# A change to a kernel

A Trainium2 kernel in raw Bass. Each change is traced through the code before it is run; then its result is given, and at the end why.

## The inputs

From the reference program:

~~~python
D_MODEL = 1024
BATCH = 1
SEQ = 256
DEPTH = 2
MLSTM_INNER = 2 * D_MODEL
MLSTM_HEADS = 4
MLSTM_HEAD_DIM = MLSTM_INNER // MLSTM_HEADS
MLSTM_CONV = 4
QKV_BLOCK = 4
MLSTM_CHUNK = 128
S5_GROUP = 16
S5_GROUPS = D_MODEL // S5_GROUP
S5_STATE = 64
S5_CHUNK = 128
DT_MIN = 0.001
DT_MAX = 0.1
D_FF = 2816
N_EXPERTS = 8
TOP_K = 2
N_EVEN = (DEPTH + 1) // 2
N_ODD = DEPTH // 2
DEEPNORM_ALPHA = (2 * DEPTH) ** 0.25
DEEPNORM_BETA = (8 * DEPTH) ** -0.25
LN_EPS = 1e-5
GRID_W = 64
CTX_LEN = 256
N_MIXERS = 3
EPS = 1e-6
ROPE_BASE = 10000.0
Q_BLOCK = 128
N_MOD = 6
MLA_HEADS = 8
MLA_NOPE = 128
MLA_ROPE = 64
MLA_V = 128
MLA_Q_RANK = 384
MLA_KV_RANK = 256
HG_HEADS = 8
HG_DK = D_MODEL // HG_HEADS
HG_DV = D_MODEL // HG_HEADS
HG_CHUNK = 64
DF_HEADS = 8
DF_DQK = D_MODEL // (2 * DF_HEADS)
DF_DV = 2 * DF_DQK
D_FF_2 = -(-(8 * D_MODEL) // (3 * 256)) * 256
N_MLA = (DEPTH + N_MIXERS - 1) // N_MIXERS
N_HG = (DEPTH + N_MIXERS - 2) // N_MIXERS
N_DF = DEPTH // N_MIXERS
def setup_inputs(seed=0):
    out = dict(first_inputs(seed))
    for name, value in second_inputs(seed + 1).items():
        if name != "x":
            out[name + "_2"] = value
    return out
def setup_inputs(seed=0):
    import zlib
    import numpy as np
    out = dict(_drawn_inputs(seed))
    spreads = {}
    factors = {'ada_b': 3.279,
     'ln_mix_g': 2.729,
     'ln_mix_b': 2.83,
     'ln_ffn_g': 2.924,
     'ln_ffn_b': 2.824,
     'mlstm_conv_b': 6.962,
     'mlstm_norm_w': 8.0,
     'mlstm_skip': 8.0,
     's5_lambda_re': 64.0,
     's5_lambda_im': 40.512,
     's5_b_re': 64.0,
     's5_b_im': 64.0,
     's5_c_re': 46.016,
     's5_c_im': 64.0,
     's5_log_dt': 55.424,
     's5_b_glu': 6.132,
     'norm1_w_2': 7.053,
     'norm2_w_2': 6.452,
     'mla_q_norm_w_2': 8.0,
     'mla_kv_norm_w_2': 8.0,
     'mla_qn_w_2': 8.0,
     'mla_qr_w_2': 8.0,
     'mla_kn_w_2': 8.0,
     'mla_kr_w_2': 8.0,
     'hg_o_norm_w_2': 27.082}
    for name, (base, spread) in spreads.items():
        noise = np.random.default_rng([zlib.crc32(name.encode()), seed]).standard_normal(out[name].shape)
        drawn = base * np.exp(spread * noise) if base else spread * noise
        out[name] = jnp.asarray(drawn.astype(out[name].dtype))
    for name, factor in factors.items():
        out[name] = (out[name] * factor).astype(out[name].dtype)
    return out
~~~

## The kernel

This version passes the check below. Parts that the changes do not touch are left out, as marked.

~~~python
from contextlib import ExitStack
import numpy as np
import concourse.bass as bass
from concourse import mybir
P = 128
F32 = mybir.dt.float32
ALU = mybir.AluOpType
ACT = mybir.ActivationFunctionType
AX = mybir.AxisListType
D = 1024
T = 256
DC = D // P
# ... lines 13 to 18 left out
DH = DI // NH
HC = DH // P
CONV = 4
FF = 2816
FC = FF // P
FSTEPS = FC // 2
NE = 8
SLOTS = 96
# ... lines 27 to 30 left out
AH = 8
# ... lines 32 to 34 left out
RING = 6
SLOT = 2048
NB = 4
# ... lines 38 to 40 left out
def shape_constants():
    p = np.arange(P)
    parts = {}
    def put(name, a):
        full = np.zeros((P, a.shape[1]), np.float32)
# ... lines 46 to 56 left out
    put("before", np.tile((np.arange(NE)[None] < np.arange(NE)[:, None]).reshape(1, -1), (P, 1)))
# ... lines 58 to 79 left out
    where, at = {}, 0
# ... lines 81 to 97 left out
def expert_tiles():
    order, late = [], None
# ... lines 100 to 143 left out
TILES = [("ada_a", 12), ("m_in", 16), ("ada_b", 36), ("m_out", 8), ("ffn0", 3 * FSTEPS), ("ada_c", 48), ("glu", 8),
         ("moe", 3 * FSTEPS * NE), ("mla_in", 3), ("mla_uq", 3), ("mla_ukv", 2), ("mla_o", 4),
         ("ffn2", 34), ("hg_z", 8), ("hg_q", 4), ("hg_i", 4), ("hg_g", 4), ("hg_o", 4),
         ("ffn3", 3 * FSTEPS)]
JOBS = [("params", 5), ("xT", 4), ("m_fold", 4), ("m_in", 16), ("m_qk", 16), ("m_fsel", 1),
        ("m_v", 8), ("m_cT", 1), ("m_rows", NH), ("m_head", 4 * NH),
# ... lines 150 to 156 stand in the diff
    _, cols = shape_constants()
    tile_of, job_of = reserve(TILES), reserve(JOBS)
    with ExitStack() as ctx:
        signals = {}
        def S(name):
            if name not in signals:
                signals[name] = ctx.enter_context(nc.semaphore(name))
            return signals[name]
        def sb(name, shape, scope=ctx):
            return scope.enter_context(nc.sbuf_tensor(name, shape, F32))
        loaded = [S(f"slot_loaded{i}") for i in range(RING)]
        tile_begun = S("tile_begun")
        bank_full = [S(f"bank_full{i}") for i in range(NB)]
        bank_out = [S(f"bank_out{i}") for i in range(NB)]
        psum = ctx.enter_context(nc.psum_tensor("psum", [P, 8, BANK], F32))
        ring = sb("ring", [P, RING, SLOT])
# ... lines 173 to 176 left out
        mod = sb("mod", [P, 4, 48, 2])
# ... lines 178 to 193 left out
        def val(base, it, inc):
            return base if it is None else it * inc + base
        more_loads = {tile_of["moe"] + n: 3 if two_experts(q) else 1
                      for n, (kind, q, _) in enumerate(EXPERT_TILES) if kind == "gate_up"}
        def wait_tile(pe, t, it=None, per=0):
            more = sum(n for m, n in more_loads.items() if m <= t and m % RING == t % RING)
            pe.wait_ge(loaded[t % RING], val(16 * (t // RING + 1 + more), it, 16 * (per // RING)))
        def wait_free(pe, j, it=None, per=0):
            if it is not None or j // NB > 0:
                pe.wait_ge(bank_out[j % NB], val(j // NB, it, per // NB))
        def wait_full(eng, j, it=None, per=0):
            eng.wait_ge(bank_full[j % NB], val(j // NB + 1, it, per // NB))
        def full(ins, j):
            ins.then_inc(bank_full[j % NB], 1)
        def out_of(ins, j):
            ins.then_inc(bank_out[j % NB], 1)
        def wait_out(eng, j, it=None, per=0):
            eng.wait_ge(bank_out[j % NB], val(j // NB + 1, it, per // NB))
        def bank(j):
            return psum[:, j % NB, :]
        def repeat(eng, n, g, body):
            whole = n // g
            if whole >= 2:
                with eng.Fori(0, whole) as it:
                    for j in range(g):
                        body(it, j)
                rest = whole * g
            else:
                rest = 0
            for j in range(rest, n):
                body(None, j)
        def after_two(eng, n, g, body):
            whole = (n - 2) // g
# ... lines 227 to 271 left out
        act_in = sb("act_in", [P, DC, T])
# ... lines 273 to 275 left out
        work = ExitStack()
# ... lines 277 to 283 left out
        order_ = sb("order", [P, 2, P], first)
# ... lines 285 to 306 left out
        work = ExitStack()
# ... lines 308 to 331 left out
        work = ExitStack()
# ... lines 333 to 357 left out
        T2 = 2 * T
        a2 = sb("a2", [P, DC, T2], second)
        ctxT = sb("ctxT", [P, DC, T], second)
        norm_gain = sb("norm_gain", [P, DC, 2], second)
        halves = (xT, ctxT)
        work = ExitStack()
# ... lines 364 to 377 left out
        oT = a2
# ... lines 379 to 381 left out
        mla_job = {key: job_of["mla_seq"] + n for n, key in enumerate(MLA_SEQ)}
# ... lines 383 to 385 left out
        def item_of(m):
            kind, h, n = MLA_ITEMS[m]
            rows = ROPE if kind in ("qr", "kr") else P
            weight = {"cq": "mla_q_norm_w_2", "ckv": "mla_kv_norm_w_2", "kr": "mla_kr_w_2", "qn": "mla_qn_w_2",
                      "qr": "mla_qr_w_2", "kn": "mla_kn_w_2"}[kind]
            slots = {"cq": (0, 1, 2), "ckv": (0, 1), "kr": (2,)}.get(kind, (m % 3,))
# ... lines 392 to 400 stand in the diff
        itok = sb("itok", [P, 4, D], work)
        ework2 = sb("ework2", [P, 2, AH, T], work)
        lbs = sb("lbs", [P, 3, 16], work)
        work.close()
        rms_sq_hg = itok.rearrange("p a d -> p (a d)").rearrange("p (c t) -> p c t", t=T2)
        ework = a2.rearrange("p c t -> p (c t)").rearrange("p (k h t) -> p k h t", k=2, h=AH)
        qb, qf = ework2[:, 0], ework2[:, 1]
        ek = ctxT
        qh, gsil = act_in, act_in
        inverse_o = small[:, 8:24]
        state = kf
        N_LEV = len(LEVELS) + 2
        def span(tensor, offset, dims):
            return bass.AP(tensor, offset, [[tensor.shape[1] * tensor.shape[2] * tensor.shape[3], P]] + dims)
        def queries(h, a, b):
            at = h * T + a * P
            return span(ework2, at, [[2 * b, P // (2 * b)], [AH * T + b, 2], [1, b]])
        def att_blocks(g, cross):
            s, t = (1, 0) if cross else (0, 0)
            at = s * AH * T2 + 2 * g * T2 + T + t
            return span(lf, at, [[T2, 2], [(-1 if cross else 1) * AH * T2 + P, 2], [1, P]])
# ... lines 422 to 432 left out
        def _(sp):
            def load(t, width, shape, src, it=None, per=0):
                if it is not None or t >= RING:
                    sp.wait_ge(tile_begun, val(t - RING + 2, it, per))
                dst = ring[:, t % RING, 0:width]
                for pattern, dims in shape:
                    dst = dst.rearrange(pattern, **dims)
                sp.dma_start(dst, src).then_inc(loaded[t % RING], 16)
# ... lines 441 to 446 left out
            def ada(t0, mat, n0, tiles):
                def body(it, j):
                    s = step_of(it, j // 2, 3)
                    load_cols(t0 + j, mat, s * BANK + n0, BANK, k0=4 * (j % 2), kc=4, it=it, per=6)
# ... lines 451 to 455 left out
            def ffn(t0, gate, up, down, steps=FSTEPS):
# ... lines 457 to 462 left out
                def body(it, j):
                    s = step_of(it, j, 2)
                    t = t0 + 2 + 3 * j
                    pair(t, s + 1, it)
                    load_rows(t + 2, down, s * 256, it=it, per=6)
                repeat(sp, steps - 1, 2, body)
                load_rows(t0 + 3 * steps - 1, down, (steps - 1) * 256)
            def stage_prep():
                sp.dma_start(cst[:], const[:, 0:cst.shape[1]]).then_inc(S("params_in"), 16)
                sp.wait_ge(S("prow_zero"), 1)
                for dst, src in prow_dmas:
                    sp.dma_start(dst, src).then_inc(S("params_in"), 16)
# ... lines 475 to 482 left out
            def stage_mlstm():
                t0 = tile_of["m_in"]
# ... lines 485 to 488 left out
                t0 = tile_of["m_out"]
# ... lines 490 to 494 left out
            def stage_s5():
# ... lines 496 to 499 left out
                t0, glu = tile_of["glu"], w["s5_w_glu"][0]
# ... lines 501 to 503 left out
            def stage_moe():
                w13, down = w["moe_w13"][0], w["moe_w2"][0]
                def gate_up_part(t, dst, q, i, g0, n):
                    e, c = chunk_at(q, g0)
                    src = w13[e, 2 * i * P:2 * (i + 1) * P].rearrange("(k p) (u n) -> p k u n", p=P, u=2)
                    for u in range(2):
                        sp.dma_start(dst[:, :, u, g0 * P:(g0 + n) * P], src[:, :, u, c * P:(c + n) * P]
                                     ).then_inc(loaded[t % RING], 16)
                for n, (kind, q, i) in enumerate(EXPERT_TILES):
# ... lines 513 to 517 left out
                    sp.wait_ge(tile_begun, t - RING + 2)
                    dst = ring[:, t % RING].rearrange("p (k u n) -> p k u n", k=2, u=2)
# ... lines 520 to 539 left out
            def stage_ffn2():
                t0 = tile_of["ffn2"]
                def body(it, j):
                    s = step_of(it, j, 3)
                    load_cols(t0 + 2 * j, w["ffn_w1_2"][0], s * 256, 256, it=it, per=6)
                    load_cols(t0 + 2 * j + 1, w["ffn_w3_2"][0], s * 256, 256, it=it, per=6)
# ... lines 546 to 552 left out
                    load_cols(tile_of["hg_z"] + i, mat, D + 256 * i, 256)
                for i in range(4):
                    load_cols(tile_of["hg_q"] + i, mat, 256 * i, 256)
                for i in range(4):
                    load_cols(tile_of["hg_i"] + i, mat, 3 * D + 256 * i, 256)
# ... lines 558 to 582 left out
        def _(pe):
# ... lines 584 to 683 left out
                def down(t, i, last_step=False):
                    wait_tile(pe, t)
                    wait_out(pe, step_job(name, i) + 1)
                    for n in range(DC):
                        for k in range(2):
                            last = pe.matmul(psum[:, NB + n // 2, (n % 2) * T:(n % 2 + 1) * T],
                                             ring[:, t % RING, k * D + n * P:k * D + (n + 1) * P],
                                             hid[:, i % 2, k], start=i == 0 and k == 0 and n % 2 == 0,
                                             stop=last_step and k == 1,
                                             skip_group_check=True)
                            if n == 0 and k == 0:
                                last.then_inc(tile_begun, 1)
                        if last_step and n % 2:
                            last.then_inc(S(f"{name}_sum"), 1)
                    if not last_step:
                        last.then_inc(S(f"{name}_down"), 1)
# ... lines 700 to 902 left out
            def stage_moe():
# ... lines 904 to 949 left out
                    def gate_up(t, q, i):
                        wait_tile(pe, t)
                        tile = ring[:, t % RING].rearrange("p (k u n) -> p k u n", k=2, u=2)
                        for r in range(3):
                            for k in range(2):
                                for g in range(4):
                                    at = chunk_at(q, g)[0] * SLOTS + 32 * r
                                    last = pe.matmul(psum[32 * g:32 * g + 32, r, 0:2 * P].rearrange("p (u n) -> p u n", u=2),
                                                     xe[:, 2 * i + k, at:at + 32], tile[:, k, :, g * P:(g + 1) * P],
                                                     start=i == 0 and k == 0, stop=i == 3 and k == 1, skip_group_check=True)
                                    if (r, k, g) == (0, 0, 0):
                                        last.then_inc(tile_begun, 1)
                            if i == 3:
                                last.then_inc(S("moe_round_full"), 1)
# ... lines 964 to 968 left out
                    def down(t, q, i):
                        wait_tile(pe, t)
                        pe.wait_ge(S("moe_hidden_turned"), q + 1)
                        for g in (2 * i, 2 * i + 1):
                            e, c = chunk_at(q, g)
                            if c == 0:
                                pe.wait_ge(*((S("moe_y_out"), e) if e else (S("scatterT_out"), 4)))
                            for r in range(3):
                                for b in range(4):
                                    a = (g % 2) * D + b * T
                                    last = pe.matmul(psum[32 * b:32 * b + 32, DOWN + r // 2, (r % 2) * T:(r % 2 + 1) * T],
                                                     q_hidT[:, q % 2, r, 32 * g:32 * g + 32], ring[:, t % RING, a:a + T],
                                                     start=c == 0 and r != 1, stop=c == FC - 1, skip_group_check=True)
                                    if (g % 2, r, b) == (0, 0, 0):
                                        last.then_inc(tile_begun, 1)
                            if c == FC - 1:
                                last.then_inc(S("moe_y_full"), 1)
# ... lines 986 to 1017 left out
                def all_tokens():
# ... lines 1019 to 1033 left out
                    for n, (kind, q, i) in enumerate(EXPERT_TILES):
                        t = tile_of["moe"] + n
                        wait_tile(pe, t)
                        if kind == "gate_up":
# ... lines 1038 to 1040 left out
                            for k in range(2):
                                for u in range(2):
                                    for g in range(4):
# ... lines 1044 to 1046 left out
                                        if (k, u, g) == (0, 0, 0):
                                            last.then_inc(tile_begun, 1)
                            if i == 3:
                                last.then_inc(S("all_full"), 1)
                        else:
                            pe.wait_ge(S("all_hidden"), q + 1)
                            for k in range(2):
                                for m in range(DC):
                                    last = pe.matmul(psum[:, NB + m // 2, (m % 2) * T:(m % 2 + 1) * T],
                                                     ring[:, t % RING, k * D + m * P:k * D + (m + 1) * P],
                                                     all_hid[:, q % 2, 2 * i + k], start=False, stop=False,
                                                     skip_group_check=True)
                                    if k == 0 and m == 0:
                                        last.then_inc(tile_begun, 1)
# ... lines 1061 to 1072 left out
            def mm_wide(j, t, col0, rows, src, kc, width, first, before=None):
                wait_free(pe, j)
                for k in range(kc):
                    if before is not None:
                        before(k)
                    at = k * width + col0
                    last = pe.matmul(bank(j)[0:rows], ring[:, t % RING, at:at + rows], src(k), start=k == 0, stop=k == kc - 1)
                    if first and k == 0:
                        last.then_inc(tile_begun, 1)
                full(last, j)
            def rms2(i, src, n=4, between=None):
# ... lines 1084 to 1091 left out
            def both_ready(i):
                def wait(k):
                    pe.wait_ge(S("a2_lat_ready"), 8 * i + k + 1)
                    pe.wait_ge(S("a2_ctx_ready"), 8 * i + k + 1)
                return wait
            def stage_mla():
                rms2(0, rms_sq)
                for key in MLA_SEQ:
# ... lines 1100 to 1110 left out
                    name, h, n, rows, dst, weight, slots = item_of(m)
# ... lines 1112 to 1144 left out
                for kind, h, k in ATTN_SEQ:
# ... lines 1146 to 1162 left out
                    else:
# ... lines 1164 to 1169 left out
                        for s in range(2):
                            last = pe.matmul(psum[:, HEAD_OUT, T:T2], vtok[:, 2 + s, h * P:(h + 1) * P], probTs[h % 2][:, 4 + s],
# ... lines 1172 to 1174 left out
                for i in range(8):
                    t = tile_of["mla_o"] + i // 2
                    if i % 2 == 0:
                        wait_tile(pe, t)
# ... lines 1179 to 1217 stand in the diff
                    t = tile_of["hg_z"] + i // 2
                    if i % 2 == 0:
                        wait_tile(pe, t)
                    mm_wide(job_of["hg_z"] + i, t, P * (i % 2), P, lambda k: a2[:, k], DC, 256, i % 2 == 0,
                            both_ready(2) if i == 0 else None)
                for i in range(4):
                    mm_pair(tile_of["hg_q"] + i, job_of["hg_q"] + i, lambda k: a2[:, k, 0:T])
                def values(i):
                    t, j = tile_of["hg_i"] + i // 2, job_of["hg_i"] + i
# ... lines 1227 to 1229 left out
                    for a in range(2):
                        tok = (2 * (i % 2) + a) * P
                        for k in range(DC):
                            last = pe.matmul(bank(j)[:, a * T:(a + 1) * T], a2[:, k, tok:tok + P],
                                             ring[:, t % RING, k * 256:(k + 1) * 256], start=k == 0, stop=k == DC - 1)
                            if i % 2 == 0 and a == 0 and k == 0:
                                last.then_inc(tile_begun, 1)
# ... lines 1237 to 1239 left out
                def level(lev):
                    pe.wait_ge(S("ek_ready"), lev + 1)
                    if lev == 0:
                        wait_out(pe, job_of["hg_q"] + 3)
# ... lines 1244 to 1271 left out
                wait_out(pe, job_of["hg_i"] + 7)
# ... lines 1273 to 1286 left out
                for h in range(AH):
# ... lines 1288 to 1291 left out
                    for d in range(2):
                        last = pe.matmul(o, state[:, d, h, T:T + P], (qf, qb)[d][:, h], start=False, stop=d == 1,
                                         skip_group_check=True)
# ... lines 1295 to 1316 left out
            def stage_ffn3():
                rms2(3, rms_sq3, 2)
                ffn("ffn3", FSTEPS, lambda k: pe.wait_ge(S("a2_lat_ready"), 24 + k + 1))
# ... lines 1320 to 1336 left out
        def _(act):
# ... lines 1338 to 1353 left out
            def silu_steps(name, steps, between=None, before_last=None):
                sil = ffn_bufs[name][1]
                def body(it, i):
                    j = step_job(name, i)
                    wait_full(act, j, it, 4)
                    if it is not None or i >= 2:
                        wait_out(act, step_job(name, i - 2) + 1, it, 4)
                    out_of(act.activation(sil[:, i % 2].rearrange("p a t -> p (a t)"), bank(j), ACT.Silu), j)
# ... lines 1362 to 1495 left out
            def stage_moe():
# ... lines 1497 to 1502 left out
                def few_tokens():
                    for g in range(16):
                        act.wait_ge(S("gathered"), g + 1)
                        act.activation(xe[:, g // 2, (g % 2) * 4 * SLOTS:(g % 2 + 1) * 4 * SLOTS],
                                       psum[:, g % 4, 0:4 * SLOTS], ACT.Copy).then_inc(S("gathered_out"), 1)
# ... lines 1508 to 1532 left out
                    for q in range(QUADS):
                        for r in range(3):
                            act.wait_ge(S("moe_round_full"), 3 * q + r + 1)
                            act.activation(q_sil[:, r], psum[:, r, 0:P], ACT.Silu).then_inc(S("moe_silu"), 1)
# ... lines 1537 to 1542 left out
                def all_tokens():
                    for q in range(QUADS):
                        act.wait_ge(S("all_full"), q + 1)
                        act.activation(all_sil, psum[:, 0:4, 0:T], ACT.Silu).then_inc(S("all_silu"), 1)
# ... lines 1547 to 1558 left out
            def rms2(i, dst, ready, halves_in, n=4):
# ... lines 1560 to 1567 left out
            def rms2_ctx(i, m, shift):
                for c in range(DC):
                    act.wait_ge(S("a2_ctx_scaled"), 4 * i + c // 2 + 1)
                    act.activation(a2[:, c, T:T2], a2[:, c, T:T2], ACT.Identity, bias=mod[:, m, shift + c, 1:2],
                                   scale=norm_gain[:, c, 1:2]).then_inc(S("a2_ctx_ready"), 1)
            def stage_mla():
                rms2(0, rms_sq, lambda c: act.wait_ge(S("x2_ready"), c // 2 + 1), (0,))
# ... lines 1575 to 1582 left out
                for kind, m, c in MLA_SEQ:
# ... lines 1584 to 1587 left out
                    elif kind == "P":
                        name, h, n, rows, dst, weight, slots = item_of(m)
# ... lines 1590 to 1593 left out
                        at = c if n > 1 else h
# ... lines 1595 to 1600 left out
                for kind, h, k in ATTN_SEQ:
                    if kind == "S":
                        act.wait_ge(S("max_ready"), 3 * h + k + 1)
                        for a in range(1 if k < 2 else 2):
                            n = T2 if k < 2 else T
                            at = 2 * k + a
                            last = act.activation(prob[:, h % 2, k, a * n:(a + 1) * n], score_bank(h, k)[:, a * n:(a + 1) * n],
                                                  ACT.Exp, bias=smax[:, h % 2, at:at + 1], scale=ATT_SCALE,
                                                  accum_out=smax[:, h % 2, 8 + at:9 + at])
                        last.then_inc(S("prob_exp"), 1)
                    elif kind == "T":
                        act.wait_ge(S("probT_full"), 3 * h + k + 1)
                        src = psum[:, P_TURNED]
                        if k < 2:
                            dst, src = probTs[h % 2][:, 0:4, k * P:(k + 1) * P], src.rearrange("p (s t) -> p s t", t=P)
                        else:
                            dst = probTs[h % 2][:, 4:6].rearrange("p s (a t) -> p a s t", a=2)
                            src = src.rearrange("p (a s t) -> p a s t", a=2, s=2)
                        act.activation(dst, src, ACT.Copy).then_inc(S("probT_out"), 1)
                    else:
                        act.wait_ge(S("head_full"), h + 1)
                        act.activation(oT[:, h], psum[:, HEAD_OUT], ACT.Copy).then_inc(S("head_out"), 1)
# ... lines 1623 to 1644 stand in the diff
                act.wait_ge(S("lb_logits_ready"), 1)
                act.activation(lbs[:, 0], lbs[:, 0], ACT.Sigmoid).then_inc(S("lb_ready"), 1)
                for i in range(16):
                    j = job_of["hg_z"] + i
# ... lines 1649 to 1652 left out
                for i in range(4):
                    j = job_of["hg_q"] + i
                    wait_full(act, j)
                    out_of(act.activation(qh[:, 2 * i:2 * i + 2], bank(j).rearrange("p (a t) -> p a t", a=2), ACT.Copy), j)
# ... lines 1657 to 1666 left out
                def keys(lev):
# ... lines 1668 to 1673 left out
                    act.activation(hi_half(ek, b), hi_half(kf[:, 1, :, 0:T], b), ACT.Copy).then_inc(S("ek_ready"), 1)
# ... lines 1675 to 1691 left out
            def stage_ffn3():
                rms2(3, rms_sq3, lambda c: wait_out(act, job_of["hg_o"] + c // 2), (0,), 2)
# ... lines 1694 to 1711 left out
        def _(dve):
# ... lines 1713 to 1767 left out
            def hidden_steps(name, steps, between=None):
                hid, sil = ffn_bufs[name]
                def body(it, i):
                    j = step_job(name, i) + 1
                    wait_out(dve, j - 1, it, 4)
                    wait_full(dve, j, it, 4)
                    if it is not None or i >= 2:
                        dve.wait_ge(S(f"{name}_down"), val(i - 1, it, 2))
                    up = bank(j).rearrange("p (a t) -> p a t", a=2)
                    out_of(dve.tensor_tensor(hid[:, i % 2], sil[:, i % 2], up, ALU.mult), j)
# ... lines 1778 to 2151 left out
            def rms2(i, m, norm, shift, dst):
# ... lines 2153 to 2170 left out
            def stage_mla():
                rms2(0, 2, "norm1_w_20", 0, [a2[:, :, 0:T], a2[:, :, T:T2]])
                for kind, m, c in MLA_SEQ:
                    if kind != "S":
                        continue
                    name, h, n, rows, dst, weight, slots = item_of(m)
# ... lines 2177 to 2217 left out
            def residual2(j0, m, gate):
                for c in range(DC):
                    j = j0 + c
                    wait_full(dve, j)
                    for k in range(2):
                        last = dve.scalar_tensor_tensor(halves[k][:, c], bank(j)[:, k * T:(k + 1) * T],
# ... lines 2224 to 2246 stand in the diff
                                  ).then_inc(S("lb_logits_ready"), 1)
                dve.wait_ge(S("lb_ready"), 1)
                dve.tensor_scalar(lbs[:, 1], lbs[:, 0], -1.0, 1.0, ALU.mult, ALU.add)
                dve.drain()
                for d in range(2):
                    for h in range(AH):
                        i = d * AH + h
                        wait_out(dve, job_of["hg_z"] + i)
# ... lines 2255 to 2267 left out
                wait_out(dve, job_of["hg_q"] + 3)
                dve.tensor_tensor(qf, qh[:], f, ALU.mult).then_inc(S("qf_ready"), 1)
                def att_out(lev):
                    for g in range(4):
                        dve.wait_ge(S("att_full"), 4 * lev + g + 1)
                        src = psum[:, NB + g].rearrange("p (h a t) -> p h a t", h=2, a=2)
                        dst = att_blocks(g, lev == N_LEV - 1)
# ... lines 2275 to 2322 left out
            def stage_ffn3():
                rms2(3, 3, "norm2_w_21", 24, [act_in[:]])
                hidden_steps("ffn3", FSTEPS)
                for c in range(DC):
                    if c % 2 == 0:
                        dve.wait_ge(S("ffn3_sum"), c // 2 + 1)
                    dve.scalar_tensor_tensor(xT[:, c], psum[:, NB + c // 2, (c % 2) * T:(c % 2 + 1) * T],
                                             mod[:, 3, 40 + c, 0:1], xT[:, c], ALU.mult, ALU.add).then_inc(S("x_final"), 1)
# ... lines 2331 to 2341 left out
        def _(pool):
# ... lines 2343 to 2414 left out
            with pool.Fori(1, DC) as c:
                for i in range(4):
                    turn_back(c, i)
            for kind, m, c in MLA_SEQ:
                if kind == "S":
                    name, h, n, rows, dst, weight, slots = item_of(m)
                    st = nstat[0:rows, m % 2]
                    pool.wait_ge(S("nrstd_ready"), m + 1)
                    for k in range(n):
                        d = dst[0:rows, k if n > 1 else h]
                        pool.tensor_tensor(d, d, st, ALU.mult)
                    pool.drain()
                    for k in range(n):
# ... lines 2428 to 2433 stand in the diff
            pool.tensor_tensor(qb, qh[:], f, ALU.mult).then_inc(S("qb_ready"), 1)
            for lev in range(1, N_LEV):
                b = LEVELS[lev - 1] if lev < N_LEV - 1 else P
                shape = [P, AH, T // (2 * b), b]
                f_lo, f_hi = lo_half(f, b)[:, :, :, 0:1], hi_half(f, b)[:, :, :, 0:1]
                if lev < N_LEV - 1:
                    pool.wait_ge(S("ek_ready"), lev + 1)
                    pool.drain()
                    pool.tensor_tensor(hi_half(k, b), hi_half(k, b), f_lo.broadcast_to(shape), ALU.mult
# ... lines 2443 to 2445 left out
                pool.tensor_tensor(lo_half(qb, b), lo_half(qb, b), f_hi.broadcast_to(shape), ALU.mult
# ... lines 2447 to 2468 left out
~~~

## The check

Each version is built for the chip and then run in the instruction-level simulator with its race detector on. The run must end, and the outputs must be finite and agree with the reference within bounds. A version can fail by a data race, a semaphore race, a deadlock, NaN or inf, wrong values, a read of memory that it has not written, or a refusal by the build. The simulator fills memory that was never written with NaN and refuses most reads of bytes that still belong to an earlier tile.

## Change 1, to the kernel above

~~~diff
--- before.py
+++ after.py
@@ -150,7 +150,7 @@
         ("m_out", 4), ("ln0", 4), ("ffn0", 2 * FSTEPS - 2), ("s_bT", 4), ("ffn0_last", 2), ("s_cT", 4), ("ln1", 4),
         ("s_pair", NPAIR), ("glu", 8), ("ln2", 4), ("router", 1), ("u_tok", 4), ("places", 1), ("ctxT", 4), ("ln3", 4), ("rms0", 3),
         ("mla_seq", len(MLA_SEQ)), ("rope", AH + 1), ("mla_o", 8), ("rms1", 3),
-        ("ffn2", 4 * FSTEPS), ("rms2", 3), ("hg_z", 16), ("hg_q", 4), ("hg_i", 8), ("hg_g0", 1),
+        ("rms2", 3), ("hg_z", 16), ("hg_q", 4), ("hg_i", 8), ("hg_g0", 1),
         ("hg_g1", 1), ("hg_wk", 8), ("hg_g2", 1), ("hg_state", 4), ("hg_g3", 1), ("hg_sums", 1), ("hg_spread", 4), ("hg_o", 4), ("rms3", 3),
         ("ffn3", 2 * FSTEPS - 2), ("ffn3_last", 2), ("outT", 4)]
 def build_program(nc, w, const, out):
@@ -392,9 +392,41 @@
             return kind, h, n, rows, mla_buf[kind], weight, slots
         work = ExitStack()
         hid2 = sb("hid2", [P, FC, T2], work)
-        sil2 = sb("sil2", [P, 2, T2], work)
+        x_sums = sb("x_sums", [P, 3, 4, T], work)
+        w_sums = sb("w_sums", [P, 2, 4, 4 * P], work)
+        hid_diff = sb("hid_diff", [P, FC // 2, T], work)
+        quads = sb("quads", [P, 2, 4 * T], work)
+        first_prod = sb("first_prod", [P, 2, T], work)
+        with_sixth = sb("with_sixth", [P, T], work)
+        with_two = sb("with_two", [P, 2, T], work)
         work.close()
         rms_sq2 = hid2[:, 0:DC]
+        N_GATE_UP = 2 * FSTEPS
+        a2_flat = a2.rearrange("p c t -> p (c t)")
+        hid_t2 = a2_flat[:, 0:FC // 2 * T].rearrange("p (k t) -> p k t", t=T)
+        hid_t4_tail = a2_flat[:, FC // 2 * T:FC // 2 * T + 3 * T].rearrange("p (k t) -> p k t", t=T)
+        def hid_t4(k):
+            return act_in[:, k] if k < 8 else hid_t4_tail[:, k - 8]
+        PRODUCT_AT = {1: (0, 0), 2: (0, 1), 5: (1, 0), 7: (1, 1), 3: (2, 0), 4: (2, 1), 6: (3, 0)}
+        def product_bank(side, m):
+            b, half = PRODUCT_AT[m]
+            return psum[:, 4 * side + b, half * T:(half + 1) * T]
+        def two_products(side, b):
+            return psum[:, 4 * side + b].rearrange("p (m t) -> p m t", t=T)
+        def weight_quarters(n):
+            tile = ring[:, (tile_of["ffn2"] + n) % RING]
+            if n < N_GATE_UP:
+                v = tile.rearrange("p (e k f s) -> p e k f s", e=2, k=4, f=2)
+                return {(f, e): v[:, e, :, f] for f in range(2) for e in range(2)}
+            kp = 2 if (n - N_GATE_UP) % 6 < 5 else 1
+            v = tile[:, 0:kp * 1024].rearrange("p (k e q f s) -> p k e q f s", k=kp, e=2, q=2, f=2)
+            return {(f, e): v[:, :, e, :, f] for f in range(2) for e in range(2)}
+        def weight_sums(n):
+            w4 = w_sums[:, n % 2]
+            if n < N_GATE_UP:
+                return [w4[:, i].rearrange("p (k s) -> p k s", s=P) for i in range(4)]
+            kp = 2 if (n - N_GATE_UP) % 6 < 5 else 1
+            return [w4[:, i, 0:kp * 256].rearrange("p (k q s) -> p k q s", k=kp, q=2) for i in range(4)]
         work = ExitStack()
         lf = sb("lf", [P, 2, AH, T2], work)
         kf = sb("kf", [P, 2, AH, T2], work)
@@ -1179,39 +1211,73 @@
                     mm_wide(job_of["mla_o"] + i, t, P * (i % 2), P, lambda k: oT[:, k], DC, 256, i % 2 == 0)
             def stage_ffn2():
                 rms2(1, rms_sq2)
-                t0, j0 = tile_of["ffn2"], job_of["ffn2"]
+                t0 = tile_of["ffn2"]
                 for k in range(DC):
                     both_ready(1)(k)
-                def body(it, i):
-                    for half in range(2):
-                        t = t0 + 2 * i + half
-                        wait_tile(pe, t, it, 6)
-                        for n in range(2):
-                            j = j0 + 4 * i + 2 * half + n
-                            wait_free(pe, j, it, 12)
-                            for k in range(DC):
-                                last = pe.matmul(bank(j), ring[:, t % RING, k * 256 + n * P:k * 256 + (n + 1) * P],
-                                                 a2[:, k], start=k == 0, stop=k == DC - 1)
-                                if n == 0 and k == 0:
-                                    last.then_inc(tile_begun, 1)
-                            full(last, j)
-                repeat(pe, FSTEPS, 3, body)
-                for i in range(12):
-                    t, k0 = t0 + 22 + i, 4 * (i % 6)
-                    wait_tile(pe, t)
-                    if i == 0:
-                        wait_out(pe, j0 + 4 * FSTEPS - 1)
-                    if i == 6:
-                        pe.wait_ge(S("x_mid_ready"), 4)
-                    kc = min(4, FC - k0)
-                    order = [(n, k) for n in range(4) for k in range(kc)] if i % 6 == 5 else [(n, k) for k in range(kc) for n in range(4)]
-                    for n, k in order:
-                        last = pe.matmul(psum[:, NB + n], ring[:, t % RING, k * 512 + n * P:k * 512 + (n + 1) * P],
-                                         hid2[:, k0 + k], start=k0 + k == 0, stop=k0 + k == FC - 1)
-                        if n == 0 and k == 0:
-                            last.then_inc(tile_begun, 1)
-                        if k0 + k == FC - 1:
-                            last.then_inc(S("ffn2_sum"), 1)
+                def gate_up(n):
+                    wait_tile(pe, t0 + n)
+                    if n >= 2:
+                        pe.wait_ge(S("quads_out"), n - 1)
+                    quarter, sums, side = weight_quarters(n), weight_sums(n), n % 2
+                    operands = {1: (quarter[0, 0], lambda k: a2[:, k, 0:T]),
+                                2: (quarter[0, 1], lambda k: a2[:, 4 + k, 0:T]),
+                                3: (sums[3], lambda k: a2[:, 4 + k, T:T2]),
+                                5: (sums[0], lambda k: x_sums[:, 0, k]),
+                                6: (sums[1], lambda k: x_sums[:, 1, k]),
+                                7: (sums[2], lambda k: a2[:, k, T:T2]),
+                                4: (quarter[1, 1], lambda k: x_sums[:, 2, k])}
+                    for m, (held, moving) in operands.items():
+                        if m == 3:
+                            pe.wait_ge(S("w_sums_ready"), n + 1)
+                        if n == 0 and m in (5, 6, 7, 4):
+                            pe.wait_ge(S("x_sums_ready"), {5: 1, 6: 2, 7: 3, 4: 4}[m])
+                        for k in range(4):
+                            last = pe.matmul(product_bank(side, m), held[:, k], moving(k), start=k == 0, stop=k == 3)
+                            if m == 1 and k == 0:
+                                last.then_inc(tile_begun, 1)
+                        if m == 2:
+                            last.then_inc(S("first_full"), 1)
+                    last.then_inc(S("quads_full"), 1)
+                def down(n):
+                    half, kk = divmod(n - N_GATE_UP, 6)
+                    wait_tile(pe, t0 + n)
+                    pe.wait_ge(S("w_sums_ready"), n + 1)
+                    if half == 0:
+                        pe.wait_ge(S("hid_diff_ready"), min(2 * kk + 2, FC // 2))
+                    quarter, sums, kp = weight_quarters(n), weight_sums(n), 2 if kk < 5 else 1
+                    operands = {1: (quarter[0, 0], lambda g: hid2[:, 2 * g, 0:T]),
+                                2: (quarter[0, 1], lambda g: hid2[:, 2 * g + 1, 0:T]),
+                                3: (sums[3], lambda g: hid2[:, 2 * g + 1, T:T2]),
+                                5: (sums[0], lambda g: hid2[:, 2 * g, T:T2]),
+                                6: (sums[1], lambda g: hid_t2[:, g]),
+                                7: (sums[2], lambda g: hid_diff[:, g]),
+                                4: (quarter[1, 1], hid_t4)}
+                    if n == N_GATE_UP:
+                        pe.wait_ge(S("quads_out"), N_GATE_UP)
+                        order = [(q, m) for m in (1, 2, 3, 5, 7, 6, 4) for q in range(2)]
+                    else:
+                        order = [(q, m) for q in range(2) for m in (1, 2, 6, 5, 7, 3, 4)]
+                    for at, (q, m) in enumerate(order):
+                        if half == 1 and kk == 0 and m == 1:
+                            pe.wait_ge(S("down_out"), q + 1)
+                        if half == 0 and m in (6, 4) and q == 0 and kk in (0, 3):
+                            pe.wait_ge(S("hid_t_ready"), (2 if kk else 0) + (1 if m == 6 else 2))
+                        held, moving = operands[m]
+                        for k in range(kp):
+                            last = pe.matmul(product_bank(q, m), held[:, k, q], moving(2 * kk + k),
+                                             start=kk == 0 and k == 0 and m in (1, 5, 3, 6), stop=kk == 5,
+                                             skip_group_check=True)
+                            if at == 0 and k == 0:
+                                last.then_inc(tile_begun, 1)
+                        if kk == 5 and m in (2, 6, 7, 4):
+                            last.then_inc(S("down_full"), 1)
+                        if kk == 5 and q == 1 and m == 3 or kk < 5 and at == 13:
+                            last.then_inc(S("quads_full"), 1)
+                for n in range(N_GATE_UP):
+                    gate_up(n)
+                for n in range(N_GATE_UP, N_GATE_UP + 12):
+                    down(n)
+                pe.wait_ge(S("down_out"), 3)
             def stage_hg():
                 rms2(2, rms_sq_hg)
                 for i in range(16):
@@ -1623,22 +1689,23 @@
             def stage_ffn2():
                 rms2(1, rms_sq2, lambda c: wait_out(act, job_of["mla_o"] + c), (0, 1))
                 rms2_ctx(1, 2, 24)
-                j0 = job_of["ffn2"]
-                def body(it, i):
-                    for n in range(2):
-                        j = j0 + 4 * i + n
-                        wait_full(act, j, it, 12)
-                        if it is not None or i >= 1:
-                            wait_out(act, j - 2, it, 12)
-                        out_of(act.activation(sil2[:, n], bank(j), ACT.Silu), j)
-                for i in range(3):
-                    body(None, i)
-                whole = (FSTEPS - 3) // 3
-                with act.Fori(0, whole) as it:
-                    for i in range(3):
-                        body(it, 3 + i)
-                for i in range(3 + 3 * whole, FSTEPS):
-                    body(None, i)
+                def first_out(n):
+                    if n >= 2:
+                        act.wait_ge(S("quads_out"), n - 1)
+                    act.wait_ge(S("first_full"), n + 1)
+                    act.activation(first_prod[:, n % 2], product_bank(n % 2, 1), ACT.Copy).then_inc(S("first_out"), 1)
+                for i in range(FSTEPS):
+                    first_out(2 * i)
+                    first_out(2 * i + 1)
+                    act.wait_ge(S("quads_out"), 2 * i + 1)
+                    act.activation(quads[:, i % 2], quads[:, i % 2], ACT.Silu).then_inc(S("gate_silu_ready"), 1)
+                act.wait_ge(S("quads_out"), N_GATE_UP)
+                for half in range(2):
+                    for q in range(2):
+                        if half:
+                            act.wait_ge(S("down_out"), q + 1)
+                        act.wait_ge(S("down_full"), 8 * half + 4 * q + 1)
+                        act.activation(first_prod[:, q], product_bank(q, 1), ACT.Copy).then_inc(S("first_out"), 1)
             def stage_hg():
                 rms2(2, rms_sq_hg, lambda c: act.wait_ge(S("x_mid_ready"), c + 1), (0, 1))
                 rms2_ctx(2, 3, 0)
@@ -2224,23 +2291,81 @@
                                                         mod[:, m, gate + c, k:k + 1], halves[k][:, c], ALU.mult, ALU.add)
                     out_of(last, j)
             def stage_ffn2():
+                t0 = tile_of["ffn2"]
+                def form_weight_sums(n):
+                    wait_tile(dve, t0 + n)
+                    if n >= 2:
+                        dve.wait_ge(S("quads_full"), n - 1)
+                    quarter, (s1, s2, s3, s4) = weight_quarters(n), weight_sums(n)
+                    dve.tensor_tensor(s1, quarter[1, 0], quarter[1, 1], ALU.add)
+                    dve.tensor_tensor(s3, quarter[0, 0], quarter[1, 0], ALU.subtract)
+                    dve.drain()
+                    dve.tensor_tensor(s2, s1, quarter[0, 0], ALU.subtract)
+                    dve.drain()
+                    dve.tensor_tensor(s4, quarter[0, 1], s2, ALU.subtract).then_inc(S("w_sums_ready"), 1)
+                form_weight_sums(0)
                 rms2(1, 2, "norm2_w_20", 24, [a2[:, :, 0:T], a2[:, :, T:T2]])
-                j0 = job_of["ffn2"]
-                def body(it, i):
-                    for n in range(2):
-                        j = j0 + 4 * i + 2 + n
-                        wait_out(dve, j - 2, it, 12)
-                        wait_full(dve, j, it, 12)
-                        at = val(2 * i + n, it, 6)
-                        out_of(dve.tensor_tensor(hid2[:, bass.ds(at, 1), :], sil2[:, n:n + 1], bank(j)[:, None, :],
-                                                 ALU.mult), j)
-                repeat(dve, FSTEPS, 3, body)
-                for c in range(DC):
-                    dve.wait_ge(S("ffn2_sum"), c + 1)
-                    for k in range(2):
-                        last = dve.scalar_tensor_tensor(halves[k][:, c], psum[:, NB + c % 4, k * T:(k + 1) * T],
-                                                        mod[:, 2, 40 + c, k:k + 1], halves[k][:, c], ALU.mult, ALU.add)
-                    last.then_inc(S("x_mid_ready"), 1)
+                dve.wait_ge(S("a2_ctx_ready"), 16)
+                dve.drain()
+                x11, x12, x21, x22 = a2[:, 0:4, 0:T], a2[:, 0:4, T:T2], a2[:, 4:8, 0:T], a2[:, 4:8, T:T2]
+                dve.tensor_tensor(x_sums[:, 0], x12, x11, ALU.subtract).then_inc(S("x_sums_ready"), 1)
+                dve.drain()
+                dve.tensor_tensor(x_sums[:, 1], x22, x_sums[:, 0], ALU.subtract).then_inc(S("x_sums_ready"), 1)
+                dve.tensor_tensor(x12, x22, x12, ALU.subtract).then_inc(S("x_sums_ready"), 1)
+                dve.drain()
+                dve.tensor_tensor(x_sums[:, 2], x21, x_sums[:, 1], ALU.subtract).then_inc(S("x_sums_ready"), 1)
+                form_weight_sums(1)
+                def gate_up_quads(n):
+                    i, side = n // 2, n % 2
+                    dst = hid2[:, 2 * i:2 * i + 2].rearrange("p c t -> p (c t)") if n % 2 else quads[:, i % 2]
+                    dve.wait_ge(S("quads_full"), n + 1)
+                    dve.wait_ge(S("first_out"), n + 1)
+                    dve.tensor_tensor(dst[:, 0:T], first_prod[:, side], product_bank(side, 2), ALU.add)
+                    dve.tensor_tensor(with_sixth[:], first_prod[:, side], product_bank(side, 6), ALU.add)
+                    dve.drain()
+                    dve.tensor_tensor(with_two[:], with_sixth[:, None, :].broadcast_to([P, 2, T]), two_products(side, 1), ALU.add)
+                    dve.drain()
+                    dve.tensor_tensor(dst[:, T:3 * T].rearrange("p (m t) -> p m t", t=T), with_two[:],
+                                      two_products(side, 2), ALU.add)
+                    dve.tensor_tensor(dst[:, 3 * T:4 * T], with_two[:, 1], product_bank(side, 5), ALU.add
+                                      ).then_inc(S("quads_out"), 1)
+                    dve.drain()
+                    if n % 2:
+                        dve.wait_ge(S("gate_silu_ready"), i + 1)
+                        dve.tensor_tensor(dst, dst, quads[:, i % 2], ALU.mult).then_inc(S("hid_pair_ready"), 1)
+                def down_quads(half, q):
+                    full, c, dst = 8 * half + 4 * q, 4 * half + 2 * q, quads[:, q]
+                    def to_residual(f, k):
+                        at = (2 * f + k) * T
+                        return dve.scalar_tensor_tensor(halves[k][:, c + f], dst[:, at:at + T], mod[:, 2, 40 + c + f, k:k + 1],
+                                                        halves[k][:, c + f], ALU.mult, ALU.add)
+                    dve.wait_ge(S("first_out"), N_GATE_UP + 2 * half + q + 1)
+                    dve.tensor_tensor(dst[:, 0:T], first_prod[:, q], product_bank(q, 2), ALU.add)
+                    dve.wait_ge(S("down_full"), full + 2)
+                    dve.tensor_tensor(with_sixth[:], first_prod[:, q], product_bank(q, 6), ALU.add)
+                    dve.drain()
+                    to_residual(0, 0)
+                    dve.wait_ge(S("down_full"), full + 3)
+                    dve.tensor_tensor(with_two[:], with_sixth[:, None, :].broadcast_to([P, 2, T]), two_products(q, 1), ALU.add)
+                    dve.drain()
+                    dve.tensor_tensor(dst[:, 3 * T:4 * T], with_two[:, 1], product_bank(q, 5), ALU.add)
+                    dve.drain()
+                    to_residual(1, 1)
+                    dve.wait_ge(S("down_full"), full + 4)
+                    dve.tensor_tensor(dst[:, T:3 * T].rearrange("p (m t) -> p m t", t=T), with_two[:],
+                                      two_products(q, 2), ALU.add).then_inc(S("down_out"), 1)
+                    dve.drain()
+                    to_residual(0, 1).then_inc(S("x_mid_ready"), 1)
+                    to_residual(1, 0).then_inc(S("x_mid_ready"), 1)
+                for n in range(N_GATE_UP):
+                    gate_up_quads(n)
+                    form_weight_sums(n + 2)
+                for n in range(N_GATE_UP, N_GATE_UP + 12):
+                    if n % 6 == 3:
+                        for q in range(2):
+                            down_quads((n - N_GATE_UP) // 6, q)
+                    if n + 2 < N_GATE_UP + 12:
+                        form_weight_sums(n + 2)
             def stage_hg():
                 rms2(2, 3, "norm1_w_21", 0, [a2[:, :, 0:T], a2[:, :, T:T2]])
                 dve.tensor_tensor(lbs[:, 0], col("lb", 16, 16), col("lb", 0, 16), ALU.subtract
@@ -2428,6 +2553,24 @@
                         d = dst[0:rows, k if n > 1 else h]
                         last = pool.tensor_scalar(d, d, col(weight, k)[0:rows], None, ALU.mult)
                     last.then_inc(S("item_normed"), 1)
+            for i in range(FSTEPS):
+                pool.wait_ge(S("hid_pair_ready"), i + 1)
+                pool.tensor_tensor(hid_diff[:, i], hid2[:, 2 * i + 1, T:T2], hid2[:, 2 * i, T:T2], ALU.subtract)
+                pool.drain()
+                pool.tensor_tensor(hid2[:, 2 * i, T:T2], hid2[:, 2 * i, T:T2], hid2[:, 2 * i, 0:T], ALU.subtract
+                                   ).then_inc(S("hid_diff_ready"), 1)
+            pool.wait_ge(S("quads_full"), N_GATE_UP)
+            pool.drain()
+            by_pair = hid2.rearrange("p (k e) t -> p k e t", e=2)
+            for a, b in ((0, 6), (6, FC // 2)):
+                pool.tensor_tensor(hid_t2[:, a:b], by_pair[:, a:b, 1, T:T2], by_pair[:, a:b, 0, T:T2], ALU.subtract
+                                   ).then_inc(S("hid_t_ready"), 1)
+                pool.drain()
+                c = min(b, 8)
+                last = pool.tensor_tensor(act_in[:, a:c], by_pair[:, a:c, 1, 0:T], hid_t2[:, a:c], ALU.subtract)
+                if b > c:
+                    last = pool.tensor_tensor(hid_t4_tail[:, 0:b - c], by_pair[:, c:b, 1, 0:T], hid_t2[:, c:b], ALU.subtract)
+                last.then_inc(S("hid_t_ready"), 1)
             f, k = lf[:, 1, :, 0:T], kf[:, 1, :, 0:T]
             pool.wait_ge(S("forget_ready"), 2)
             wait_out(pool, job_of["hg_q"] + 3)
~~~

### Trace

1. Hunks in order.
- JOBS: drops `("ffn2", 4 * FSTEPS)`, so later job numbers fall by 44.
- Buffers: `sil2` goes. `x_sums`, `w_sums`, `hid_diff`, `quads`, `first_prod`, `with_sixth` and `with_two` come in, with views `hid_t2` and `hid_t4` over `a2` and `act_in`.
- PE: 22 `gate_up` tiles and 12 `down` tiles as seven products over all 8 PSUM banks. Semaphores are `first_full`, `quads_full`, `down_full`, `w_sums_ready`, `x_sums_ready`, `hid_diff_ready`, `hid_t_ready`, `quads_out`, `down_out`.
- ACT: copies product 1 into `first_prod` and applies Silu in `quads`.
- DVE: weight sums, activation sums, combination, residual; `x_mid_ready` is kept.
- Pool: `hid_diff`, an in-place change of `hid2`, then `hid_t2` and `hid_t4`.

2. Jobs. 44 is a multiple of NB = 4, so later jobs keep their bank and the per-bank counts shift together. Gate products reuse banks 0-3 after `both_ready(1)`, by which time the rms1 statistics have been consumed. This closes.

3. Is the algebra right? The sums are s1 = A21+A22, s2 = s1-A11, s3 = A11-A21, s4 = A12-s2. The moving sides are x12-x11, x22-that, x22-x12, x21-second. Then `dst[:, 0:T]` is P1+P2. `with_two` is P1+P6 plus (P5, P7). Bank 2 adds (P3, P4), and the last quarter is P1+P6+P7+P5. These are the four Winograd outputs with signs matching. The order lands as f0 lat, f0 ctx, f1 lat, f1 ctx, which is `hid2[:, 2i:2i+2]` flattened. Values close.

4. Tile views. Gate: 2·4·2·128 = 2048, matching the old `k * 256 + n * P`. Down: k·1024 + e·512 + q·256 + f·128 matches the old `k * 512 + n * P`; at kk = 5, kp = 1 covers chunks 20 and 21. Output c = 4·half + 2q + f matches `to_residual`.

5. Accumulation bits. In `down`, `start` is set only for m in (1, 5, 3, 6) at kk = 0, k = 0. Pairs sharing a bank are (1,2), (5,7), (3,4). Both orders issue the first member before the second, so the second finds clear bits and overwrites, as the Trainium skill's PSUM page describes. In `gate_up` each group ends before its bank-mate starts. This closes.

6. PSUM conflicts. ACT reads product 1 after `first_full`, when PE has left bank 0 of that side for banks 2, 1 and 3. DVE reads product 2 after `first_out`. In `down` at kk = 5, `down_full` rises after m = 2, 6, 7, 4 while PE moves through banks 0, 3, 1, 2, and DVE reads 0, 3, 1, 2 at counts +1 (through `first_out`), +2, +3, +4. Half 1 waits `down_out` q+1 before m = 1. No operand pair puts two PSUM inputs on DVE. Closes.

7. Ring and DVE. SP reloads on `tile_begun`, which shows PE past the old tile; PE passed `w_sums_ready` n+1 there, so DVE has finished reading it. `form_weight_sums(n)` waits `quads_full` n-1, one increment per tile. At kk = 5 that increment sits on q = 1, m = 3, the last product that reads the sums. `form_weight_sums(23)` runs at n = 21 and (24) at n = 22, so no tile is skipped. No cycle: PE tile 27 needs `w_sums_ready` 28, formed at n = 25, before `down_quads` at n = 27.

8. Pool. `hid_diff` reads x12, a drain follows, then x12 becomes T1 in place and `hid_diff_ready` rises; PE waits 2, 4, 6, 8, 10, 11. `hid_t2` overwrites `a2` after `quads_full` 22, so gate reads of `a2` are done. PE waits `hid_t_ready` 1 and 2 at kk = 0, 3 and 4 at kk = 3. `hid_t4_tail` ends at 14·256 of 16·256 columns. Closes.

9. Space, in bytes from the scope's base. hid2 is 0-45056, x_sums to 57344, w_sums to 73728, hid_diff to 84992, quads to 93184, first_prod to 95232, with_sixth to 96256, with_two to 98304. The hg scope has lf 32768, kf 32768, itok 16384, ework2 16384 and lbs 192, a total of 98496. The new scope is no larger than the one already fitting, so space closes.

10. The same sum raises a new question. The hg scope opens after `work.close()`, so it lies over the ffn2 scope, assuming both start at one base. `itok` begins at 65536. Formerly ffn2 ended at 49152, below `itok`. Now `w_sums[:, 1]` is exactly 65536-73728, equal to the first half of `itok`. `rms_sq_hg` is `itok` viewed as 8 chunks of 2048 bytes, so chunks 0-3 lie on `w_sums[:, 1, 0..3]`.

11. Who writes `rms_sq_hg`, and when? ACT, in `rms2(2, rms_sq_hg, lambda c: act.wait_ge(S("x_mid_ready"), c + 1), (0, 1))`. `x_mid_ready` reaches 4 after the two half-0 `down_quads`, so chunks 0-3 are released by half 0 alone. ACT's own program arrives there after its last copy, which waits `down_full` 8·1 + 4·1 + 1 = 13.

12. What is PE still reading at `down_full` = 13? The count 13 is tile n = 33 (kk = 5, half 1), q = 1, m = 2. The order for q = 1 is 1, 2, 6, 5, 7, 3, 4, so m = 6, 5, 7 and 3 still read `sums[1]`, `sums[0]`, `sums[2]`, `sums[3]`. With 33 % 2 = 1 these are in `w_sums[:, 1]`. For q = 1, `sums[0]` is bytes 66048-66560 minus 512, that is 512 to 1023 past 65536.

13. Correction to the last figure in step 12: `sums[0][:, 0, 1]` covers 66048-66559 (65536 + 512 onward). ACT's chunk 0 writes 65536-67583, which contains it. `sums[1]` is likewise inside chunk 1.

14. Does anything order the write after the reads? The last PE event ACT has seen is `down_full` 13. `x_mid_ready` 1-4 comes from half 0. `quads_full` 34, which follows m = 3, is not waited on by ACT. `pe.wait_ge(S("down_out"), 3)` holds PE, not ACT. The body of ACT's `rms2` (lines 1560-1567) is left out; the printed readiness wait for these squares is only `x_mid_ready`. Chunks 4-7 (73728-81920) wait for 5 or more and meet `hid_diff[:, 0:8]`; the last tile reads only `hid_diff[:, 10]`, from 83968, so those are safe.

15. Could DVE's early sums clash with MLA data? `form_weight_sums(0)` follows the MLA residual, which needs the `mla_o` matmuls, after all attention reads. That closes.

16. Weighing. Algebra, banks, counts and space hold. The one fault is ACT's square of hg chunk 0 written over weight sums that PE still reads in tile 33. On the printed lines it is unordered on every schedule, and the race detector would meet it near the end of ffn2. What remains uncertain is the unprinted body of `rms2` and the shared base. The forecast is a data race in SBUF.

Verdict before the run: it fails with a data race (chance of passing: 22 in 100).

### Result

The version failed with a data race.

~~~text
RaceCondition: Single-core race (core 0)
WRITE(itok) without proper synchronization with prior op READ(w_sums) which is PE instruction #10197, but this WRITE is only synchronized with PE instructions through #10195.
Prior Instruction I-17815 :  PE Matmult out=[dt.float32@psum_set+2560:[[4096, 128], [1, 256]]] in=[dt.float32@hid2_set+10496:[[11264, 128], [1, 256]], dt.float32@w_sums_set+2176:[[4096, 128], [1, 128]]] start_tensor_calc=False stop_tensor_calc=True tile_size=(128, 128) tile_position=(0, 0) 
Current Instruction I-20970 : ACT Activation wait:S[x_mid_ready]>=1 out=[dt.float32@itok_set:[[4096, 128], [1, 256]]] in=[dt.float32@xT_set:[[2048, 128], [1, 256]], 0, 1, 0] func=ActivationFunctionType.Square 
~~~

## Trying a fix

Steps 10 to 14 found this. The message's ACT Square into `itok` waits only `x_mid_ready` 1; PE #10197 reads `w_sums` at element 2176 for product 5. ACT needs the final `quads_full`, raised after product 3, the last reader of the sums.

~~~diff
--- before.py
+++ after.py
@@ -1708,4 +1708,5 @@
                         act.activation(first_prod[:, q], product_bank(q, 1), ACT.Copy).then_inc(S("first_out"), 1)
             def stage_hg():
+                act.wait_ge(S("quads_full"), N_GATE_UP + 12)
                 rms2(2, rms_sq_hg, lambda c: act.wait_ge(S("x_mid_ready"), c + 1), (0, 1))
                 rms2_ctx(2, 3, 0)
~~~

`quads_full` ends at 22 + 12 = 34, and the last increment follows every read of `w_sums`; product 4 reads only the ring and `a2`. PE reaches it without anything further from ACT, so no cycle arises. Chunks 4 to 7 over `hid_diff` are ordered by `x_mid_ready` 5 and later. A hidden second fault, in the left-out hg lines or in the values, is the remaining risk, and it looks modest. Chance of passing: 86 in 100.

The patched version passed the check.

The run confirms that ordering ACT behind `quads_full` 34 ends the race, and the check met no second fault; the version was not run on a chip. The patch cures the fault for chunks 0 to 3 at once. It gives up only the overlap of ACT's first squares with products 6, 5, 7 and 3 of tile 33, q = 1. The layout stays, and the printed lines show no further place to mend.

## Why change 1 failed

The rule is the checker's: a write over bytes that another engine read must be ordered after that read. Readiness of the data being squared does not supply this order, because `x_mid_ready` 1 to 4 comes from half 0 while tile 33 belongs to half 1. Before the change ffn2 ended at 49152, below `itok`. The Trainium skill's overview calls unsynchronised concurrent access a real hazard, so a chip could compute wrong products.

The trace in hindsight. The forecast was right, and by the real cause: steps 10 to 14 decided it. Step 12's "bytes 66048-66560 minus 512" is false: the q = 1 part of `sums[0]` is 66048-66559, nothing subtracted; step 13 mends it. Step 2's "Gate products reuse banks 0-3" is short: odd tiles use side 1, banks 4-7, whose earlier use it never closed. Step 16's "one fault" names chunk 0 alone, which is too narrow: chunks 1 to 3, released by `x_mid_ready` 2 to 4 in half 0, lay unordered over `sums[1]` to `sums[3]` in the same way. The one wait in the patched version stands before the whole `rms2` call and covers all four. Step 15 rested partly on left-out attention lines, and steps 9, 10 and 14 on an assumed shared base and an unprinted `rms2` body. The message bears out the overlap and the first square's wait; for chunks 1 to 3 the case rests on the offsets and on the printed `rms2` call, whose body stays left out.

To carry over. When a scope grows under a later scope at the same base, add up byte offsets of both and, for each new overlap, check that the later write is ordered after the last read or write of those bytes by every engine, not only after the data it consumes is ready.
